# Block-causal mask of the MLA scores moved from a PE matmul to a VectorE write in PSUM, with the mask table and constant setup reduced to match

A Trainium2 kernel in raw Bass, reviewed for correctness before it was run.

## The reference

~~~python
import jax, jax.numpy as jnp
from jax import lax
import numpy as np
D_MODEL = 2048
BATCH = 1
SEQ = 512
DEPTH = 1
CHUNK = 64
WINDOW = 128
WINDOW_CHUNKS = WINDOW // CHUNK
ROPE_THETA = 10000.0
EPS = 1e-6
Q_BLOCK = 128
MASK_VALUE = -1e30
A_HEADS = 16
A_KV_HEADS = 2
A_HEAD_DIM = 64
A_WIDTH = A_HEADS * A_HEAD_DIM
B_HEADS = 8
B_Q_LORA = 512
B_KV_LORA = 256
B_NOPE = 128
B_ROPE = 64
B_V = 128
B_WIDTH = B_HEADS * B_V
MIX_WIDTH = A_WIDTH + B_WIDTH
A_Q_COLS = A_WIDTH
A_K_COLS = A_KV_HEADS * A_HEAD_DIM
A_V_COLS = A_KV_HEADS * A_HEAD_DIM
A_G_COLS = A_WIDTH
B_CQ_COLS = B_Q_LORA
B_CKV_COLS = B_KV_LORA
B_KR_COLS = B_ROPE
B_G_COLS = B_WIDTH
IN_COLS = A_Q_COLS + A_K_COLS + A_V_COLS + A_G_COLS + B_CQ_COLS + B_CKV_COLS + B_KR_COLS + B_G_COLS
kernel_name = "hybrid_swa_sink_mla_gated_block"
def rms_norm(x, w):
    xf = x.astype(jnp.float32)
    y = xf * lax.rsqrt(jnp.mean(xf * xf, axis=-1, keepdims=True) + EPS)
    return (y * w.astype(jnp.float32)).astype(x.dtype)
def rope_tables(positions, dim):
    inv_freq = 1.0 / (ROPE_THETA ** (jnp.arange(0, dim, 2, dtype=jnp.float32) / dim))
    ang = positions.astype(jnp.float32)[:, None] * inv_freq[None, :]
    return jnp.cos(ang), jnp.sin(ang)
def apply_rope(t, cos, sin):
    half = t.shape[-1] // 2
    t1, t2 = t[..., :half], t[..., half:]
    c = cos[None, :, None, :].astype(t.dtype)
    s = sin[None, :, None, :].astype(t.dtype)
    return jnp.concatenate([t1 * c - t2 * s, t2 * c + t1 * s], axis=-1)
def split_columns(h):
    sizes = [A_Q_COLS, A_K_COLS, A_V_COLS, A_G_COLS, B_CQ_COLS, B_CKV_COLS, B_KR_COLS, B_G_COLS]
    offs = [int(o) for o in np.cumsum(sizes)[:-1]]
    return jnp.split(h, offs, axis=-1)
def swa_sink_attention(q, k, v, sinks):
    bsz, seq = q.shape[0], q.shape[1]
    n_chunks = seq // CHUNK
    groups = A_HEADS // A_KV_HEADS
    qc = q.reshape(bsz, n_chunks, CHUNK, A_KV_HEADS, groups, A_HEAD_DIM)
    def band(t):
        tc = t.reshape(bsz, n_chunks, CHUNK, A_KV_HEADS, A_HEAD_DIM)
        shifted = [jnp.pad(tc, ((0, 0), (j, 0), (0, 0), (0, 0), (0, 0)))[:, :n_chunks]
                   for j in range(WINDOW_CHUNKS - 1, -1, -1)]
        return jnp.concatenate(shifted, axis=2)
    kb, vb = band(k), band(v)
    scale = A_HEAD_DIM ** -0.5
    scores = jnp.einsum('bcqhgd,bckhd->bhgcqk', qc, kb).astype(jnp.float32) * scale
    chunk_idx = jnp.arange(n_chunks)[:, None]
    back = (WINDOW_CHUNKS - 1) - jnp.arange(WINDOW_CHUNKS * CHUNK)[None, :] // CHUNK
    valid = (chunk_idx - back) >= 0
    scores = jnp.where(valid[None, None, None, :, None, :], scores, MASK_VALUE)
    sink = jnp.broadcast_to(
        sinks.astype(jnp.float32).reshape(A_KV_HEADS, groups)[None, :, :, None, None, None],
        scores.shape[:-1] + (1,))
    probs = jax.nn.softmax(jnp.concatenate([scores, sink], axis=-1), axis=-1)[..., :-1]
    out = jnp.einsum('bhgcqk,bckhd->bcqhgd', probs.astype(v.dtype), vb)
    return out.reshape(bsz, seq, A_WIDTH)
def mla_attention(q_nope, q_rope, k_nope, k_rope, v):
    bsz, seq = q_nope.shape[0], q_nope.shape[1]
    n_blocks = seq // Q_BLOCK
    scale = (B_NOPE + B_ROPE) ** -0.5
    k_chunk = jnp.arange(seq) // CHUNK
    def to_blocks(t):
        return jnp.moveaxis(t.reshape((bsz, n_blocks, Q_BLOCK) + t.shape[2:]), 1, 0)
    def one_block(args):
        qn, qr, blk = args
        s = (jnp.einsum('bqhd,bkhd->bhqk', qn, k_nope)
             + jnp.einsum('bqhd,bkd->bhqk', qr, k_rope)).astype(jnp.float32) * scale
        q_chunk = (blk * Q_BLOCK + jnp.arange(Q_BLOCK)) // CHUNK
        allowed = k_chunk[None, :] <= q_chunk[:, None]
        s = jnp.where(allowed[None, None], s, MASK_VALUE)
        p = jax.nn.softmax(s, axis=-1)
        return jnp.einsum('bhqk,bkhd->bqhd', p.astype(v.dtype), v)
    out = lax.map(one_block, (to_blocks(q_nope), to_blocks(q_rope), jnp.arange(n_blocks)))
    out = jnp.moveaxis(out, 0, 1)
    return out.reshape(bsz, seq, B_WIDTH)
def setup_inputs(seed: int = 0) -> dict:
    key = jax.random.key(seed)
    ks = jax.random.split(key, 10)
    f32 = jnp.float32
    x = jax.random.normal(ks[0], (BATCH, SEQ, D_MODEL), f32)
    norm_in_w = 1.0 + 0.02 * jax.random.normal(ks[1], (D_MODEL,), f32)
    w_in = jax.random.normal(ks[2], (D_MODEL, IN_COLS), f32) * D_MODEL ** -0.5
    sinks_a = jax.random.normal(ks[3], (A_HEADS,), f32)
    q_a_norm_w = 1.0 + 0.02 * jax.random.normal(ks[4], (B_Q_LORA,), f32)
    w_q_b = jax.random.normal(ks[5], (B_Q_LORA, B_HEADS * (B_NOPE + B_ROPE)), f32) * B_Q_LORA ** -0.5
    kv_a_norm_w = 1.0 + 0.02 * jax.random.normal(ks[6], (B_KV_LORA,), f32)
    w_kv_b = jax.random.normal(ks[7], (B_KV_LORA, B_HEADS * (B_NOPE + B_V)), f32) * B_KV_LORA ** -0.5
    w_out = jax.random.normal(ks[8], (MIX_WIDTH, D_MODEL), f32) * MIX_WIDTH ** -0.5
    final_norm_w = 1.0 + 0.02 * jax.random.normal(ks[9], (D_MODEL,), f32)
    return {"x": x, "norm_in_w": norm_in_w, "w_in": w_in, "sinks_a": sinks_a,
            "q_a_norm_w": q_a_norm_w, "w_q_b": w_q_b, "kv_a_norm_w": kv_a_norm_w,
            "w_kv_b": w_kv_b, "w_out": w_out, "final_norm_w": final_norm_w}
def reference(x, norm_in_w, w_in, sinks_a, q_a_norm_w, w_q_b, kv_a_norm_w, w_kv_b, w_out, final_norm_w):
    bsz, seq = x.shape[0], x.shape[1]
    positions = jnp.arange(seq, dtype=jnp.int32)
    cos_a, sin_a = rope_tables(positions, A_HEAD_DIM)
    cos_b, sin_b = rope_tables(positions, B_ROPE)
    for _ in range(DEPTH):
        h = rms_norm(x, norm_in_w)
        proj = jnp.einsum('bsd,dc->bsc', h, w_in)
        a_q, a_k, a_v, a_g, b_cq, b_ckv, b_kr, b_g = split_columns(proj)
        qa = apply_rope(a_q.reshape(bsz, seq, A_HEADS, A_HEAD_DIM), cos_a, sin_a)
        ka = apply_rope(a_k.reshape(bsz, seq, A_KV_HEADS, A_HEAD_DIM), cos_a, sin_a)
        va = a_v.reshape(bsz, seq, A_KV_HEADS, A_HEAD_DIM)
        out_a = swa_sink_attention(qa, ka, va, sinks_a) * jax.nn.silu(a_g)
        qb = jnp.einsum('bsr,rc->bsc', rms_norm(b_cq, q_a_norm_w), w_q_b)
        qb = qb.reshape(bsz, seq, B_HEADS, B_NOPE + B_ROPE)
        qb_nope = qb[..., :B_NOPE]
        qb_rope = apply_rope(qb[..., B_NOPE:], cos_b, sin_b)
        kvb = jnp.einsum('bsr,rc->bsc', rms_norm(b_ckv, kv_a_norm_w), w_kv_b)
        kvb = kvb.reshape(bsz, seq, B_HEADS, B_NOPE + B_V)
        kb_nope, vb = kvb[..., :B_NOPE], kvb[..., B_NOPE:]
        kb_rope = apply_rope(b_kr[:, :, None, :], cos_b, sin_b)[:, :, 0, :]
        out_b = mla_attention(qb_nope, qb_rope, kb_nope, kb_rope, vb) * jax.nn.silu(b_g)
        mixed = jnp.concatenate([out_a, out_b], axis=-1)
        x = x + jnp.einsum('bsc,cd->bsd', mixed, w_out)
    return rms_norm(x, final_norm_w)
_drawn_inputs = setup_inputs
def setup_inputs(seed=0):
    import zlib
    import numpy as np
    out = dict(_drawn_inputs(seed))
    spreads = {}
    factors = {'norm_in_w': 8.0,
     'sinks_a': 8.0,
     'q_a_norm_w': 8.0,
     'kv_a_norm_w': 8.0,
     'final_norm_w': 2.786}
    for name, (base, spread) in spreads.items():
        noise = np.random.default_rng([zlib.crc32(name.encode()), seed]).standard_normal(out[name].shape)
        drawn = base * np.exp(spread * noise) if base else spread * noise
        out[name] = __import__('jax').numpy.asarray(drawn.astype(out[name].dtype))
    for name, factor in factors.items():
        out[name] = (out[name] * factor).astype(out[name].dtype)
    return out
~~~

## The kernel before

This version passed the check below.

Parts that the change does not touch are left out, as marked.

~~~python
from contextlib import ExitStack
import concourse.bass as bass
import numpy as np
from concourse import mybir
ALU = mybir.AluOpType
ACT = mybir.ActivationFunctionType
AX = mybir.AxisListType
F32 = mybir.dt.float32
F32R = mybir.dt.float32r
BF16 = mybir.dt.bfloat16
P = 128
D_MODEL, SEQ = 2048, 512
CHUNK = 64
EPS = 1e-6
MASK_VALUE = -1e30
A_HEADS, A_KV_HEADS, A_DIM = 16, 2, 64
B_HEADS, B_NOPE, B_ROPE, B_V = 8, 128, 64, 128
Q_LORA, KV_LORA = 512, 256
A_SCALE = A_DIM ** -0.5
B_SCALE = (B_NOPE + B_ROPE) ** -0.5
K_IN = D_MODEL // P
TOK = SEQ // P
A_TILES = A_HEADS * A_DIM // P
B_TILES = B_HEADS * B_V // P
MIX_TILES = A_TILES + B_TILES
CQ_T, CKV_T = Q_LORA // P, KV_LORA // P
CE = 1024
# ... lines 28 to 30 left out
KR_AT = 6
QA_LAST = 13
SPLIT_A_AT = QA0 + 14
# ... lines 34 to 37 left out
CHUNKS = WO0 + 32
RAW, HL = 2, 4
XS = 4
WARM = 14
AHEAD = 3
T_CQ, T_KR, T_QA, T_GT = 4, 8, 9, 17
T_PB = T_GT + 16
PAIRS = B_HEADS // 2
PB_TILES = 7
A_QUADS, A_CHUNKS = 4, SEQ // CHUNK
AT_SCORES = [{4: 0, 7: 1, 9: 2, 12: 3}] + [{2: 0, 5: 1, 8: 2, 11: 3}] * 3
AT_TRANSPOSE = [{7: 0, 9: 1, 12: 2, 14: 3}] + [{5: 0, 8: 1, 11: 2, 14: 3}] * 3
AT_PV = [{9: 0, 11: 1, 14: 2, 16: 3}] + [{7: 0, 10: 1, 13: 2, 16: 3}] * 3
Q_SPLIT_AT, GATED_AT = 13, 1
LATENT_AT = {9: 0, 10: 1, 12: 2, 13: 3}
B_STEPS = ("S0 F S1 L F T0 S2 F T1 S3 F T2 S4 F T3 S5 F S6 F V0 T4 S7 F T5 F T6 F T7 F").split()
B_PIECES = [((4, (0, 1)),), ((4, (2, 3)),), ((5, (0, 1)),), ((5, (2, 3)),), ((0, (0, 1)),), ((6, (0, 1)),), ((6, (2, 3)),),
            ((3, (0, 1)),), ((1, (0, 1)),), ((2, (0, 1)),), ()]
CHUNK_OF_TILE = (0, 2, 2, 0, 0, 1, 1)
TILE_ORDER = (4, 5, 0, 6, 3, 1, 2)
TILE_POS = {j: n for n, j in enumerate(TILE_ORDER)}
SPLIT = {j: n for n, j in enumerate(j for j in TILE_ORDER if j != 4)}
B_SPLITS, B_OWN_SPLITS = {4: 5, 5: 0, 6: 6, 8: 3}, [{0: (1,), 1: (2,)}, {0: (1,), 1: (2,)}, {0: (1,), 1: (2,)}, {0: (1, 2)}]
B_CHUNKS = [{1: (5,), 3: (6,), 10: (7,)}, {1: (8,), 3: (9,), 10: (10,)}, {1: (11,), 3: (12,), 10: (13,)},
            {1: (14,), 2: (15,), 4: (16,), 7: (17,), 9: (18,)}]
B_ROTARY = [{3: (0, 1), 4: (2,), 5: (3,), 6: (4,), 7: (5,)}] + [{2: (0, 1), 3: (2,), 4: (3,), 5: (4,), 6: (5,)}] * 3
B_ROTARY_FIRST, B_ROTARY_SECOND, B_ROTARY_HIGH = 8, 1, (0, 1, 1, 0)
B_TAKE = (9, 7, 7, 7)
T_BANK = (6, 6, 7, 6, 6, 6, 5, 6)
M_AT = {2: 2, 4: 3, 5: 4, 7: 5, 9: 6}
OUT_PIECES = [2, 1, 1, 1, 1, 1, 2, 2, 2, 1, 2]
def build(nc, w_stream, x_t, x_nat, gains, final_w, tables, out):
    with ExitStack() as ctx:
        def sem(name):
            return ctx.enter_context(nc.semaphore(name))
        def bank(name):
            return ctx.enter_context(nc.psum_tensor(name, [P, 512], F32))
        base = (nc.sbuf_base + 31) // 32 * 32
        place = [base]
        def at(name, shape, dt, offset):
            return nc.alloc_sbuf_tensor_at(name, shape, dt, offset=offset)
        def region(nbytes):
            start = place[0]
            place[0] += (nbytes + 31) // 32 * 32
            return start
        r_x = region(2 * K_IN * SEQ * 4)
        x_hi = at("x_hi", [P, K_IN, SEQ], F32R, r_x)
        x_lo = at("x_lo", [P, K_IN, SEQ], F32R, r_x + K_IN * SEQ * 4)
        KB = 1024
# ... lines 87 to 90 left out
        b_tmp = at("b_tmp", [P, 2, SEQ], F32, r_x + 28 * KB)
        r_mixed = region(MIX_TILES * SEQ * 4)
        mixed = at("mixed", [P, MIX_TILES, SEQ], F32, r_mixed)
        w_raw = at("w_raw", [P, RAW, CE], F32, region(RAW * CE * 4))
        w_hi = at("w_hi", [P, HL, CE], F32R, region(HL * CE * 4))
        w_lo = at("w_lo", [P, HL, CE], F32R, region(HL * CE * 4))
        gain = at("gain", [P, 38], F32, region(38 * 4))
        g_in, g_q, g_kv, sinks = gain[:, 0:16], gain[:, 16:20], gain[:, 20:22], gain[:, 22:38]
        neg_sinks = at("neg_sinks", [P, A_HEADS], F32, region(64))
        eps = at("eps", [P, 1], F32, region(4))
        preloaded = at("preloaded", [P, 1], F32, region(4))
        ident = at("ident", [P, P], F32, region(512))
        ones = at("ones", [P, P], F32, region(512))
        fold = at("fold", [P, P], F32, region(512))
        r_sums = region(512)
        ones_r = at("ones_r", [P, P], F32R, r_sums)
        fold_r = at("fold_r", [P, P], F32R, r_sums)
        ident_bf = at("ident_bf", [P, P], BF16, region(256))
        mask_bf = at("mask_bf", [P, 2, 2, CHUNK], BF16, region(512))
        st_a = at("st_a", [P, 2, 6, 4], F32, region(192))
        st_b = at("st_b", [P, 4, 4], F32, region(64))
        sumsq = at("sumsq", [P, TOK, 4], F32, region(64))
        fin = at("fin", [P, TOK, 3], F32, region(48))
        rstd = at("rstd", [P, SEQ], F32, region(2048))
        r_rot = region(4096)
        cos_r = at("cos_r", [P, SEQ], F32, r_rot)
        sin_r = at("sin_r", [P, SEQ], F32, r_rot + 2048)
        gate_tmp = at("gate_tmp", [P, 2, SEQ], F32, r_rot)
        cos_b = [at("cos_b0", [P, SEQ], F32, r_x + 48 * KB), at("cos_b", [P, SEQ], F32, r_rot)]
        sin_b = [at("sin_b0", [P, SEQ], F32, r_x + 50 * KB), at("sin_b", [P, SEQ], F32, r_rot + 2048)]
        r_ckv = region(8192)
        ckv_hi = at("ckv_hi", [P, CKV_T, SEQ], F32R, r_ckv)
        ckv_lo = at("ckv_lo", [P, CKV_T, SEQ], F32R, r_ckv + 4096)
        fw = at("fw", [P, D_MODEL], F32, r_ckv)
        r_cq = region(8192)
        cq = at("cq", [P, CQ_T, SEQ], F32, r_cq)
        kr_hi = at("kr_hi", [P, SEQ], F32R, region(2048))
        kr_lo = at("kr_lo", [P, SEQ], F32R, region(2048))
        r_tmp = region(6144)
        t1 = at("t1", [P, SEQ], F32, r_tmp)
        t2 = at("t2", [P, SEQ], F32, r_tmp + 2048)
        t3 = at("t3", [P, SEQ], F32, r_tmp + 4096)
        t1_r, t2_r, t3_r = (at(f"t{n + 1}_r", [P, SEQ], F32R, r_tmp + 2048 * n) for n in range(3))
        r4 = region(36 * KB)
        xs = at("xs", [P, 2, CE], F32, r4)
        sq = at("sq", [P, 2, CE], F32, r4 + 8 * KB)
# ... lines 137 to 139 left out
        ckv = at("ckv", [P, CKV_T, SEQ], F32, r4 + 20 * KB)
        v_t = at("v_t", [P, CHUNK + SEQ], F32, r4 + 24 * KB)
        qs = at("qs", [P, 2, A_CHUNKS, 2, CHUNK], F32R, r4)
        ks_hi = at("ks_hi", [P, CHUNK + SEQ], F32R, r4 + 8 * KB)
        ks_lo = at("ks_lo", [P, CHUNK + SEQ], F32R, r4 + 8 * KB + 2304)
        va = at("va", [P, A_CHUNKS, 2, A_DIM], F32R, r4 + 12 * KB + 512)
        pa = at("pa", [P, 2, 4, P], F32, r4 + 16 * KB + 512)
        o_low = at("o_low", [P, 2, 2, CHUNK], F32, r4 + 20 * KB + 512)
        pta_hi = at("pta_hi", [P, SEQ], F32R, r4 + 21 * KB + 512)
        pta_lo = at("pta_lo", [P, SEQ], F32R, r4 + 23 * KB + 512)
        k_dup = at("k_dup", [P, A_KV_HEADS, SEQ], F32, r4 + 26 * KB + 512)
        v_f = at("v_f", [P, A_CHUNKS, P], F32, r4 + 30 * KB + 512)
        qn_hi, qn_lo, kn_hi, kn_lo, qr, vb_hi, vb_lo = ([] for _ in range(7))
        for par, r in enumerate((r_x, r4)):
            for n, (kept, name) in enumerate(((qn_hi, "qn_hi"), (qn_lo, "qn_lo"), (kn_hi, "kn_hi"), (kn_lo, "kn_lo"), (qr, "qr"))):
                kept.append(at(f"{name}{par}", [P, 2, SEQ], F32R, r + 4 * KB * n))
            vb_hi.append(at(f"vb_hi{par}", [P, TOK, 2 * P], F32R, r + 20 * KB))
            vb_lo.append(at(f"vb_lo{par}", [P, TOK, 2 * P], F32R, r + 24 * KB))
        pb = at("pb", [P, 4, SEQ], F32, r4 + 28 * KB)
        m_at = [r_cq, r_x, r_x + 8 * KB, r_x + 16 * KB, r_x + 32 * KB, r_x + 40 * KB, r_x + 24 * KB, r_x + 48 * KB]
# ... lines 160 to 163 left out
        y_gained = at("y_gained", [P, SEQ], F32, r4 + 34 * KB)
        fin_t = at("fin_t", [P, 4], F32, region(16))
        HALF, BY_ACT = SEQ // 2, 896
        assert place[0] <= nc.sbuf_usable_end, place[0]
        xs_at = [xs[:, 0, :], xs[:, 1, :]] + [mixed[:, 2 * i:2 * i + 2, :].rearrange("p a b -> p (a b)") for i in range(2)]
        sq_at = [acc[:, :], sq[:, 0, :], sq[:, 1, :]] + [mixed[:, 2 * i:2 * i + 2, :].rearrange("p a b -> p (a b)") for i in range(2, 7)]
        B = [bank(f"bank{i}") for i in range(8)]
        def turned(w):
            u, n = w % 8, P * (w % 4 + 1)
            return B[T_BANK[u]][:, 0:n]
        w_landed = [sem(f"w_landed{i}") for i in range(RAW)]
        w_hi_ready, w_lo_ready, w_used = sem("w_hi_ready"), sem("w_lo_ready"), sem("w_used")
        x_landed = [sem(f"x_landed{i}") for i in range(XS)]
        x_first, x_hi_ready, x_lo_ready, x_squared, x_summed = sem("x_first"), sem("x_hi_ready"), sem("x_lo_ready"), sem("x_squared"), sem("x_summed")
        gains_landed, tables_landed, rot_landed = sem("gains_landed"), sem("tables_landed"), sem("rot_landed")
        fold_landed, kr_folded = sem("fold_landed"), sem("kr_folded")
        y0_landed, y_landed = sem("y0_landed"), sem("y_landed")
        consts_set = sem("consts_set")
        norm_hi, norm_sum, norm_total, norm_root, norm_recip = sem("norm_hi"), sem("norm_sum"), sem("norm_total"), sem("norm_root"), sem("norm_recip")
        proj_done, proj_evac, gate_evac = sem("proj_done"), sem("proj_evac"), sem("gate_evac")
        rotated, lat_scaled, lat_hi, lat_lo = sem("rotated"), sem("lat_scaled"), sem("lat_hi"), sem("lat_lo")
        v_turned, v_kept, squares = sem("v_turned"), sem("v_kept"), sem("squares")
        a_zeroed, a_q_hi, a_q_lo, a_kv_hi, a_kv_lo = sem("a_zeroed"), sem("a_q_hi"), sem("a_q_lo"), sem("a_kv_hi"), sem("a_kv_lo")
        a_scores, a_max, a_shift, a_exp, a_recip, a_probs = sem("a_scores"), sem("a_max"), sem("a_shift"), sem("a_exp"), sem("a_recip"), sem("a_probs")
        a_low = sem("a_low")
        a_turned, a_pt_hi, a_pt_lo, a_pv, a_out = sem("a_turned"), sem("a_pt_hi"), sem("a_pt_lo"), sem("a_pv"), sem("a_out")
        gate_silu, gated = sem("gate_silu"), sem("gated")
        cqs_split, b_hi, b_lo = sem("cqs_split"), sem("b_hi"), sem("b_lo")
        b_rot_evac, b_rot, b_rot_hi, b_rot_lo = sem("b_rot_evac"), sem("b_rot"), sem("b_rot_hi"), sem("b_rot_lo")
        b_scores, b_max, b_exp, b_recip, b_probs = sem("b_scores"), sem("b_max"), sem("b_exp"), sem("b_recip"), sem("b_probs")
        b_turned, b_pt_hi, b_pt_lo, b_pv, b_out = sem("b_turned"), sem("b_pt_hi"), sem("b_pt_lo"), sem("b_pv"), sem("b_out")
        m_hi, m_lo, m_lo_pool = sem("m_hi"), sem("m_lo"), sem("m_lo_pool")
        o_done, o_evac, o_squared, o_gained, o_sum, o_total, o_root = sem("o_done"), sem("o_evac"), sem("o_squared"), sem("o_gained"), sem("o_sum"), sem("o_total"), sem("o_root")
        o_recip, o_scaled, o_scaled_act, stored = sem("o_recip"), sem("o_scaled"), sem("o_scaled_act"), sem("stored")
        block = ctx.enter_context(nc.Block())
        @block.sync
        def _(sp):
            for j in range(8):
                if j >= RAW:
                    sp.wait_ge(w_lo_ready, j - 1)
                sp.dma_start(w_raw[:, j % RAW, :], w_stream[j, :, :]).then_inc(w_landed[j % RAW], 16)
                if j >= XS:
                    sp.wait_ge(x_lo_ready, j - XS + 1)
                    sp.wait_ge(x_squared, j - XS + 1)
                sp.dma_start(xs_at[j % XS], x_t[j, :, :]).then_inc(x_landed[j % XS], 16)
            with sp.Fori(0, (CHUNKS - 8) // RAW) as i:
                for s in range(RAW):
                    sp.wait_ge(w_lo_ready, RAW * i + (7 + s))
# ... lines 212 to 224 left out
        def _(pool):
# ... lines 226 to 229 left out
            def b_tile_low(p, j):
                n, par = 6 * p + SPLIT[j], p % 2
                pool.wait_ge(b_hi, n + 1)
                src = b_tmp[:, n % 2, :]
                if j in (1, 2):
                    dst, hi = vb_lo[par][:, 2 * j - 2:2 * j, :], vb_hi[par][:, 2 * j - 2:2 * j, :]
                    src = src.rearrange("p (a b) -> p a b", a=2)
                else:
                    dst, hi = (kn_lo, kn_hi) if j in (0, 3) else (qn_lo, qn_hi)
                    dst, hi = dst[par][:, j in (3, 6), :], hi[par][:, j in (3, 6), :]
                pool.tensor_tensor(dst, src, hi.bitcast(F32), ALU.subtract).then_inc(b_lo, 1)
            def mixed_low(j):
                pool.wait_ge(m_hi, j + 1)
# ... lines 243 to 293 left out
        def _(act):
# ... lines 295 to 311 left out
            def preload(func):
                act.activation(preloaded[:, :], eps[:, :], func)
            act.wait_ge(consts_set, 1)
            preload(ACT.Copy)
            high_part(0, 0)
# ... lines 317 to 325 left out
            def root(n, total, width):
                act.wait_ge(norm_total, n)
                act.wait_ge(consts_set, 1)
                act.activation(t2[:, :], total, ACT.Sqrt, bias=eps[:, :], scale=1.0 / width).then_inc(norm_root, 1)
            def a_split_k(t):
                act.wait_ge(a_scores, 4 * t)
                act.activation(ks_hi[:, CHUNK:], k_dup[:, t // 2, :], ACT.Copy).then_inc(a_kv_hi, 1)
            def a_split_v(t):
                act.wait_ge(a_pv, 4 * t + 1)
# ... lines 335 to 386 left out
            for t in range(4):
# ... lines 388 to 412 left out
                for ct in range(4):
                    act.wait_ge(gate_evac, 4 * t + (TOK + ct + 1))
                    dst = gate_tmp[:, ct, :] if ct < 2 else mixed[:, 2 * t + A_TILES + ct - 2, :]
                    act.activation(dst, dst, ACT.Silu).then_inc(gate_silu, 1)
            def b_rotary_high(p, h):
                own = slice(64 * h, 64 * h + 64)
                act.wait_ge(b_rot, p + 1)
                act.activation(qr[p % 2][own, h, :], t3[own, :], ACT.Copy, scale=B_SCALE).then_inc(b_rot_hi, 1)
            def b_tile_high(p, j):
# ... lines 422 to 430 left out
                else:
                    dst, src = {0: kn_hi, 3: kn_hi, 5: qn_hi, 6: qn_hi}[j][par][:, {0: 0, 3: 1, 5: 0, 6: 1}[j], :], bk[:, :]
                act.activation(dst, src, ACT.Copy, scale=scale).then_inc(b_hi, 1)
            def b_expo(w):
                u = w % 8
                n = P * (u % 4 + 1)
                act.wait_ge(b_max, w + 1)
                act.activation(B[4 + u % 2][:, 0:n], B[4 + u % 2][:, 0:n], ACT.Exp, bias=st_b[:, u % 4, 0:1],
                               accum_out=st_b[:, u % 4, 2:3]).then_inc(b_exp, 1)
            def b_pt_high(w):
                i = w % 4
# ... lines 442 to 446 left out
            def mixed_high(j):
                if j == 0:
                    act.wait_ge(lat_lo, 2 + CQ_T)
                elif j < 3:
                    act.wait_ge(b_scores, 24)
                elif j == 3 or j == 6:
                    act.wait_ge(b_pv, 7)
# ... lines 454 to 507 left out
            def out_squares(n):
                for t in range(TOK):
                    act.wait_ge(o_evac, 4 * n + (t + 5))
                    act.wait_ge(o_squared, 4 * n + (t + 1))
                    act.activation(junk[:, :], y[:, t, bass.ds(SEQ * n, SEQ)], ACT.Square, accum_out=sumsq[:, t, bass.ds(n, 1)]).then_inc(o_squared, 1)
            act.sem_inc(o_squared, 1)
            for s in range(4, 8):
                c = WO0 + AHEAD + s
# ... lines 516 to 533 left out
            act.wait_ge(o_evac, 12 + 3 + 5)
            act.wait_ge(o_squared, 12 + 3 + 1)
            act.activation(junk[:, 0:HALF], y[:, 3, 3 * SEQ:3 * SEQ + HALF], ACT.Square, accum_out=fin_t[:, 0:1]).then_inc(o_squared, 1)
            act.wait_ge(o_squared, 12 + 3 + 2)
            act.wait_ge(o_sum, 4)
            act.activation(fin_t[:, 3:4], fin_t[:, 0:1], ACT.Identity, bias=fin_t[:, 2:3], scale=1.0 / D_MODEL).then_inc(o_squared, 1)
            act.wait_ge(o_squared, 12 + 3 + 3)
            act.wait_ge(o_sum, 5)
            act.activation(fin[:, 3, 1:2], fin_t[:, 1:2], ACT.Sqrt, bias=fin_t[:, 3:4], scale=1.0 / D_MODEL).then_inc(o_root, 1)
            act.wait_ge(o_recip, 4)
            act.wait_ge(o_gained, 12)
            act.activation(y[:, 3, 0:BY_ACT], y[:, 3, 0:BY_ACT], ACT.Copy, scale=fin[:, 3, 2:3]).then_inc(o_scaled_act, 1)
            act.wait_ge(o_scaled_act, 4)
            act.dma_start(out[0, P * 3:, 0:BY_ACT], y[:, 3, 0:BY_ACT]).then_inc(stored, 16)
        @block.vector
        def _(dve):
            dve.memset(eps[:, :], EPS).then_inc(consts_set, 1)
            dve.memset(ones[:, :], 1.0).then_inc(consts_set, 1)
            dve.memset(mask_bf[:, :, :, :], 0.0).then_inc(consts_set, 1)
            dve.wait_ge(consts_set, 3)
            dve.memset(mask_bf[:, 0, :, :], MASK_VALUE)
            dve.memset(v_t[:, 0:CHUNK], 0.0)
            dve.memset(mask_bf[0:64, 1, :, :], MASK_VALUE).then_inc(consts_set, 1)
            dve.sem_inc(a_pt_lo, 1)
            dve.sem_inc(a_out, 1)
            dve.sem_inc(b_pt_lo, 1)
            dve.sem_inc(b_out, 1)
            dve.sem_inc(o_evac, 4)
            dve.wait_ge(gains_landed, 16)
            dve.tensor_scalar(neg_sinks[:, :], sinks, -1.0, None, ALU.mult).then_inc(consts_set, 1)
            def w_low(c):
                dve.wait_ge(w_hi_ready, c + 1)
                dve.tensor_tensor(w_lo[:, c % HL, :], w_raw[:, c % RAW, :], w_hi[:, c % HL, :].bitcast(F32), ALU.subtract).then_inc(w_lo_ready, 1)
            def x_sum(i):
                dve.wait_ge(x_squared, i + 1)
                if i >= 2:
                    dve.wait_ge(x_summed, i - 1)
                dve.tensor_tensor(acc[:, :], acc[:, :], sq_at[i], ALU.add).then_inc(x_summed, 1)
            for j in range(8):
                w_low(j)
                for h in range(2):
# ... lines 575 to 585 left out
            dve.wait_ge(tables_landed, 48)
            dve.tensor_copy(ident_bf[:, :], ident[:, :]).then_inc(consts_set, 1)
            dve.wait_ge(x_summed, 7)
            dve.tensor_copy(ones_r[:, :], ones[:, :])
# ... lines 590 to 599 left out
            dve.tensor_tensor(cos_r[:, :], cos_r[:, :], rstd[:, :], ALU.mult)
            dve.tensor_tensor(sin_r[:, :], sin_r[:, :], rstd[:, :], ALU.mult).then_inc(consts_set, 1)
            dve.wait_ge(consts_set, 7)
            def rotate_terms(src, cos, sin, count, evac=proj_evac):
                dve.tensor_tensor(t1[:, :], src[:, :], cos[:, :], ALU.mult)
# ... lines 605 to 615 left out
            dve.wait_ge(proj_done, 2)
            dve.tensor_tensor(v_t[:, CHUNK:], B[1][:, :], rstd[:, :], ALU.mult).then_inc(proj_evac, 1)
            for j in range(CKV_T):
                dve.wait_ge(proj_done, 3 + j)
# ... lines 620 to 667 left out
            dve.memset(ks_hi[:, 0:CHUNK].bitcast(F32), 0.0)
            dve.memset(ks_lo[:, 0:CHUNK].bitcast(F32), 0.0).then_inc(a_zeroed, 1)
            dve.sem_inc(gate_evac, 4)
            def turn_queries(m):
# ... lines 672 to 708 left out
            def a_split_k(t):
                dve.wait_ge(a_kv_hi, t + 1)
                dve.tensor_tensor(ks_lo[:, CHUNK:], k_dup[:, t // 2, :], ks_hi[:, CHUNK:].bitcast(F32), ALU.subtract).then_inc(a_kv_lo, 1)
            def a_split_v(t):
                dve.wait_ge(a_kv_hi, t + 2)
# ... lines 714 to 716 left out
            def a_split_q(t):
                for e in range(2):
                    h, o = slice(64 * e, 64 * e + 64), slice(64 - 64 * e, 128 - 64 * e)
                    dve.wait_ge(a_q_hi, 2 * t + e + 1)
                    ins = dve.tensor_tensor(qs[o, :, :, e, :], mixed[h, 2 * t:2 * t + 2, :].rearrange("p m (c q) -> p m c q", q=CHUNK),
                                            qs[h, :, :, e, :].bitcast(F32), ALU.subtract)
                ins.then_inc(a_q_lo, 1)
# ... lines 724 to 734 left out
            for t in range(4):
# ... lines 736 to 760 left out
                for ct in range(4):
                    dve.wait_ge(proj_done, 4 * t + (T_GT + ct + 1))
                    if ct < 2 and t > 0:
                        dve.wait_ge(gated, 2 * t)
                    dst = gate_tmp[:, ct, :] if ct < 2 else mixed[:, 2 * t + A_TILES + ct - 2, :]
                    dve.tensor_tensor(dst, B[ct][:, :], rstd[:, :], ALU.mult).then_inc(gate_evac, 1)
                    if ct == 1:
                        a_take(t, AT_PV[t][16])
# ... lines 769 to 783 left out
            def b_tile_low(j):
                par, bk = 0, B[TILE_POS[j] % 4]
                dve.wait_ge(b_hi, SPLIT[j] + 1)
                if j >= 5:
                    hi, lo = qn_hi[0][:, j - 5, :], qn_lo[0][:, j - 5, :]
                    dve.scalar_tensor_tensor(out=lo, in0=bk[:, :], scalar=B_SCALE, op0=ALU.mult, in1=hi.bitcast(F32), op1=ALU.subtract)\
                        .then_inc(b_lo, 1)
                    return
                if j in (1, 2):
                    dst, hi, src = vb_lo[par][:, 2 * j - 2:2 * j, :], vb_hi[par][:, 2 * j - 2:2 * j, :], bk[:, :].rearrange("p (a b) -> p a b", a=2)
                else:
                    dst, hi, src = kn_lo[par][:, j // 3, :], kn_hi[par][:, j // 3, :], bk[:, :]
                dve.tensor_tensor(dst, src, hi.bitcast(F32), ALU.subtract).then_inc(b_lo, 1)
            def b_rotary_low(p, h):
                own, other = slice(64 * h, 64 * h + 64), slice(64 - 64 * h, 128 - 64 * h)
                dve.wait_ge(b_rot_hi, 2 * p + h + 1)
                dve.scalar_tensor_tensor(out=qr[p % 2][other, h, :], in0=t3[own, :], scalar=B_SCALE, op0=ALU.mult,
                                         in1=qr[p % 2][own, h, :].bitcast(F32), op1=ALU.subtract).then_inc(b_rot_lo, 1)
            def b_maxima(w):
                u = w % 8
                n = P * (u % 4 + 1)
                dve.wait_ge(b_scores, w + 1)
                dve.reduce_max(st_b[:, u % 4, 0:1], B[4 + u % 2][:, 0:n], AX.X, negate=True).then_inc(b_max, 1)
            def b_normalise(w):
                u = w % 8
                n = P * (u % 4 + 1)
                dve.wait_ge(b_exp, w + 1)
                dve.reciprocal(st_b[:, u % 4, 3:4], st_b[:, u % 4, 2:3]).then_inc(b_recip, 1)
                dve.wait_ge(b_recip, w + 1)
                dve.wait_ge(b_turned, w + 1)
                dve.tensor_scalar(pb[:, u % 4, 0:n], B[4 + u % 2][:, 0:n], st_b[:, u % 4, 3:4], None, ALU.mult).then_inc(b_probs, 1)
            def b_pt_low(w):
                i = w % 4
                dve.wait_ge(b_pt_hi, w + 1)
                dve.tensor_tensor(ptb_lo[:, 0:i + 1, P * i:P * i + P], turned(w).rearrange("p (a b) -> p a b", a=i + 1),
                                  ptb_hi[:, 0:i + 1, P * i:P * i + P].bitcast(F32), ALU.subtract).then_inc(b_pt_lo, 1)
            def b_take(head):
                dve.wait_ge(b_pv, head + 2)
                m = mixed[:, A_TILES + head, :]
                dve.tensor_tensor(m, B[7][:, :], m, ALU.mult).then_inc(b_out, 1)
            for part in range(6):
# ... lines 825 to 920 left out
        def _(pe):
            def three(dst, ah, al, bh, bl, start, stop, frees_chunk=False):
                ins = pe.matmul(dst, ah, bh, start=start, stop=False)
                if frees_chunk:
# ... lines 925 to 935 left out
            def rotary_key(half):
                for n in range(8):
                    k, both = 8 * half + n, w_hi[:, (KR0 + half) % HL, P * n:P * n + P]
                    ins = pe.matmul(B[4][:, :], both, x_hi[:, k, :], start=k == 0, stop=False)
                    if n == 0:
                        ins.then_inc(w_used, 1)
                    ins = pe.matmul(B[4][:, :], both, x_lo[:, k, :], start=False, stop=k == K_IN - 1)
                if half == 1:
                    ins.then_inc(proj_done, 1)
            pe.sem_inc(a_turned, 2)
            pe.sem_inc(a_pv, 1)
            pe.sem_inc(b_turned, 4)
            pe.sem_inc(b_pv, 1)
            pe.wait_ge(consts_set, 2)
            for n in range(WARM):
                if n == 12:
                    pe.wait_ge(w_hi_ready, 1)
                pe.matmul(B[7][:, 0:P], ones[:, :], ones[:, :], start=True, stop=True)
            for k in range(2):
                if k == 0:
# ... lines 956 to 958 left out
                for ct in range(4):
                    o = SEQ * k + P * ct
                    pe.matmul(B[ct][:, :], w_hi[:, 0, o:o + P], x_hi[:, k, :], start=k == 0, stop=False)
                if k == 0:
                    pe.wait_ge(w_lo_ready, 1)
                for ct in range(4):
                    o = SEQ * k + P * ct
                    pe.matmul(B[ct][:, :], w_lo[:, 0, o:o + P], x_hi[:, k, :], start=False, stop=False)
            pe.wait_ge(x_lo_ready, 1)
            for k in range(2):
                for ct in range(4):
                    o = SEQ * k + P * ct
                    pe.matmul(B[ct][:, :], w_hi[:, 0, o:o + P], x_lo[:, k, :], start=False, stop=False)
            for s in range(1, 8):
                pe.wait_ge(w_lo_ready, KV0 + s + 1)
                pe.wait_ge(x_lo_ready, s + 1)
                for ct in range(4):
                    columns(KV0 + s, (0, 1, 2, 3), (ct,), (2 * s, 2 * s + 1), ct == 0)
            pe.wait_ge(consts_set, 2)
            def added(bk, table, hi, lo):
                pe.matmul(bk[:, :], table[:, :], hi[:, :], start=True, stop=False)
                return pe.matmul(bk[:, :], table[:, :], lo[:, :], start=False, stop=True)
            pe.wait_ge(norm_sum, 1)
            added(B[7], ones_r, t2_r, t3_r).then_inc(norm_total, 1)
# ... lines 983 to 988 left out
            for s in range(QA_LAST):
# ... lines 990 to 1011 left out
                if s == 3:
                    pe.wait_ge(proj_evac, T_KR)
                    pe.wait_ge(tables_landed, 48)
                    for c in range(A_CHUNKS):
                        ins = pe.transpose(B[6 + c // 4][:, P * (c % 4):P * (c % 4) + P], v_t[:, CHUNK * c:CHUNK * c + P], ident[:, :])
                    ins.then_inc(v_turned, 1)
                    pe.wait_ge(norm_sum, 2)
# ... lines 1019 to 1025 left out
                        pe.wait_ge(w_lo_ready, c + 1)
                    columns(c, (4, 5, 6, 7), (ct,), (2 * (s % 8), 2 * (s % 8) + 1), ct == (0 if s == QA_LAST else 3))
            pe.wait_ge(proj_evac, T_QA + 4)
            def a_score(t, u):
                slot = u % 2
                if t > 0 or u >= 2:
                    pe.wait_ge(a_probs, A_QUADS * t + u - 1)
                if t == 0 and u < 2:
                    pe.wait_ge(proj_evac, T_QA + 5 + u)
                for c in range(2):
                    keys = slice(CHUNK * (2 * u + c), CHUNK * (2 * u + c) + P)
                    for m in range(2):
                        dst = B[4 + slot][:, P * (2 * c + m):P * (2 * c + m) + P]
                        q = qs[:, m, 2 * u + c, :, :].rearrange("p e q -> p (e q)")
                        pe.matmul(dst, q, ks_hi[:, keys], start=c == 0 and m == 0, stop=False)
                        ins = pe.matmul(dst, q, ks_lo[:, keys], start=False, stop=u > 0 and c == 1 and m == 1)
                if u == 0:
                    none = B[4 + slot][:, 0:2 * P].rearrange("p (m b) -> p m b", m=2)[:, :, 0:CHUNK]
                    ins = pe.matmul(none, ident_bf[:, :], mask_bf[:, 0, :, :], start=False, stop=True)
                ins.then_inc(a_scores, 1)
            def a_transpose(t, u):
                slot = u % 2
                pe.wait_ge(a_probs, A_QUADS * t + u + 1)
                pe.wait_ge(a_pt_lo, A_QUADS * t + u + 1)
                if t == 0 and u == 0:
                    pe.wait_ge(proj_evac, T_QA + 7)
                for k in range(4):
                    ins = pe.transpose(B[6][:, P * k:P * k + P], pa[:, slot, k, :], ident[:, :])
                ins.then_inc(a_turned, 1)
            def a_product(t, i):
                pe.wait_ge(a_pt_lo, A_QUADS * t + i + 2)
                pe.wait_ge(a_out, A_QUADS * t + i + 1)
                if t == 0 and i == 0:
                    pe.wait_ge(proj_evac, T_QA + 8)
                if i == 0:
                    pe.wait_ge(a_kv_lo, t // 2 * 2 + 2)
                for c in range(2):
                    v, of_chunk = va[:, 2 * i + c, :, :].rearrange("p a b -> p (a b)"), slice(2 * P * c, 2 * P * c + 2 * P)
                    pe.matmul(B[7][:, of_chunk], v, pta_hi[:, of_chunk], start=c == 0, stop=False)
                    ins = pe.matmul(B[7][:, of_chunk], v, pta_lo[:, of_chunk], start=False, stop=c == 1)
                ins.then_inc(a_pv, 1)
            pe.wait_ge(consts_set, 6)
            for t in range(4):
                for hf in range(16):
# ... lines 1070 to 1098 left out
            def b_project(p, j, ks):
# ... lines 1100 to 1107 left out
                if j in (1, 2):
                    for tt in range(2):
                        tok = 2 * (j - 1) + tt
                        for k in ks:
                            o = 256 * k
                            ins = three(bk[:, 256 * tt:256 * tt + 256], ckv_hi[:, k, P * tok:P * tok + P], ckv_lo[:, k, P * tok:P * tok + P],
                                        w_hi[:, slot, o:o + 256], w_lo[:, slot, o:o + 256], k == 0, k == CKV_T - 1,
                                        2 if j == 1 and tt == 0 and k == 0 else 0)
                else:
                    rhs_hi, rhs_lo = (ckv_hi, ckv_lo) if j < 4 else (cqs_hi, cqs_lo)
                    step = P if j == 4 else 2 * P
                    for k in ks:
                        o = step * k + (P if j in (3, 6) else 0) + (SEQ if j in (0, 3) else 0)
                        if p == 0 and j == 4:
                            pe.wait_ge(lat_lo, 3 + k)
                        ins = three(bk[:, :], w_hi[:, slot, o:o + P], w_lo[:, slot, o:o + P], rhs_hi[:, k, :], rhs_lo[:, k, :],
                                    k == 0, last and k == ks[-1], k == 0 and j == 4)
                if last:
                    ins.then_inc(proj_done, 1)
            def b_score(w):
                h, i, par = w % 8 // 4, w % 4, w // 8 % 2
                n = P * (i + 1)
                if w >= 2:
                    pe.wait_ge(b_probs, w - 1)
                if w % 8 == 1 and w > 1:
                    pe.wait_ge(b_pt_lo, w - 1)
                if i == 0:
                    pe.wait_ge(b_rot_lo, 2 * (w // 8) + h + 1)
                    pe.wait_ge(b_lo, 6 * (w // 8) + (2, 4)[h])
                dst = B[4 + w % 2][:, 0:n]
                q = slice(P * i, P * i + P)
                pe.matmul(dst, qr[par][:, h, q], kr_hi[:, 0:n], start=True, stop=False)
                pe.matmul(dst, qr[par][:, h, q], kr_lo[:, 0:n], start=False, stop=False)
                three(dst, qn_hi[par][:, h, q], qn_lo[par][:, h, q], kn_hi[par][:, h, 0:n], kn_lo[par][:, h, 0:n], False, False)
                pe.matmul(B[4 + w % 2][:, n - CHUNK:n], ident_bf[:, :], mask_bf[:, 1, 0, :], start=False, stop=True).then_inc(b_scores, 1)
            def b_transpose(w):
                pe.wait_ge(b_probs, w + 1)
                if T_BANK[w % 8] == 5:
                    pe.wait_ge(b_probs, w + 2)
                elif T_BANK[w % 8] == 7:
                    pe.wait_ge(b_out, w // 4 + 1)
                    pe.wait_ge(a_out, 17)
                elif w > 0 and T_BANK[(w - 1) % 8] != 6:
                    pe.wait_ge(b_pt_lo, w)
                else:
                    pe.wait_ge(b_pt_lo, w + 1)
                for kt in range(w % 4 + 1):
                    ins = pe.transpose(turned(w)[:, P * kt:P * kt + P], pb[:, w % 4, P * kt:P * kt + P], ident[:, :])
                ins.then_inc(b_turned, 1)
            def b_product(head):
                h, par = head % 2, head // 2 % 2
                pe.wait_ge(b_pt_lo, 4 * head + 5)
                pe.wait_ge(b_out, head + 1)
                if head % 2 == 0:
                    pe.wait_ge(b_lo, 6 * (head // 2) + 6)
                for kt in range(TOK):
                    v = slice(P * h, P * h + P)
                    ins = three(B[7][:, P * kt:SEQ], vb_hi[par][:, kt, v], vb_lo[par][:, kt, v],
                                ptb_hi[:, kt, P * kt:SEQ], ptb_lo[:, kt, P * kt:SEQ], kt == 0, kt == TOK - 1)
                ins.then_inc(b_pv, 1)
# ... lines 1168 to 1172 left out
            def out_rows(n, s, t, frees_chunk):
                slot = (WO0 + s) % HL
                for kk in range(2):
                    ins = three(B[t][:, :], mx_hi[s][:, kk, P * t:P * t + P], mx_lo[s][:, kk, P * t:P * t + P],
                                w_hi[:, slot, SEQ * kk:SEQ * kk + SEQ], w_lo[:, slot, SEQ * kk:SEQ * kk + SEQ],
                                s == 0 and kk == 0, s == 7 and kk == 1, frees_chunk and kk == 0)
# ... lines 1179 to 1257 left out
def rotary_tables():
# ... lines 1259 to 1265 left out
    fold = np.tile(np.eye(P // 2), (2, 2))
    return np.ascontiguousarray(np.concatenate([np.eye(P), cos, sin, fold], axis=1).astype(np.float32))
def kernel(x, norm_in_w, w_in, sinks_a, q_a_norm_w, w_q_b, kv_a_norm_w, w_kv_b, w_out, final_norm_w):
# ... lines 1269 to 1283 left out
    args = [nc.dram_tensor(name, a.shape, mybir.dt.from_np(a.dtype), kind="ExternalInput").ap() for name, a in arrays.items()]
    args.append(nc.dram_tensor("out", (1, SEQ, D_MODEL), F32, kind="ExternalOutput").ap())
# ... lines 1286 to 1289 left out
~~~

## The change

The latent-attention scores no longer get their mask from an extra bf16 identity matmul on the PE. VectorE instead writes `MASK_VALUE` straight into the 64 × 64 corner of the score bank that the first query chunk may not see, just before the row maximum. The score group now ends with the last of its three split products. The mask table shrinks to the one all-masked block that the sliding-window part still needs, and the constant setup is shortened while the later `consts_set` counts stay the same.

~~~diff
--- before.py
+++ after.py
@@ -105,9 +105,9 @@
         r_sums = region(512)
         ones_r = at("ones_r", [P, P], F32R, r_sums)
         fold_r = at("fold_r", [P, P], F32R, r_sums)
         ident_bf = at("ident_bf", [P, P], BF16, region(256))
-        mask_bf = at("mask_bf", [P, 2, 2, CHUNK], BF16, region(512))
+        mask_bf = at("mask_bf", [P, 2, CHUNK], BF16, region(256))
         st_a = at("st_a", [P, 2, 6, 4], F32, region(192))
         st_b = at("st_b", [P, 4, 4], F32, region(64))
         sumsq = at("sumsq", [P, TOK, 4], F32, region(64))
         fin = at("fin", [P, TOK, 3], F32, region(48))
@@ -189,9 +189,9 @@
         a_turned, a_pt_hi, a_pt_lo, a_pv, a_out = sem("a_turned"), sem("a_pt_hi"), sem("a_pt_lo"), sem("a_pv"), sem("a_out")
         gate_silu, gated = sem("gate_silu"), sem("gated")
         cqs_split, b_hi, b_lo = sem("cqs_split"), sem("b_hi"), sem("b_lo")
         b_rot_evac, b_rot, b_rot_hi, b_rot_lo = sem("b_rot_evac"), sem("b_rot"), sem("b_rot_hi"), sem("b_rot_lo")
-        b_scores, b_max, b_exp, b_recip, b_probs = sem("b_scores"), sem("b_max"), sem("b_exp"), sem("b_recip"), sem("b_probs")
+        b_scores, b_masked, b_max, b_exp, b_recip, b_probs = sem("b_scores"), sem("b_masked"), sem("b_max"), sem("b_exp"), sem("b_recip"), sem("b_probs")
         b_turned, b_pt_hi, b_pt_lo, b_pv, b_out = sem("b_turned"), sem("b_pt_hi"), sem("b_pt_lo"), sem("b_pv"), sem("b_out")
         m_hi, m_lo, m_lo_pool = sem("m_hi"), sem("m_lo"), sem("m_lo_pool")
         o_done, o_evac, o_squared, o_gained, o_sum, o_total, o_root = sem("o_done"), sem("o_evac"), sem("o_squared"), sem("o_gained"), sem("o_sum"), sem("o_total"), sem("o_root")
         o_recip, o_scaled, o_scaled_act, stored = sem("o_recip"), sem("o_scaled"), sem("o_scaled_act"), sem("stored")
@@ -548,13 +548,11 @@
         @block.vector
         def _(dve):
             dve.memset(eps[:, :], EPS).then_inc(consts_set, 1)
             dve.memset(ones[:, :], 1.0).then_inc(consts_set, 1)
-            dve.memset(mask_bf[:, :, :, :], 0.0).then_inc(consts_set, 1)
-            dve.wait_ge(consts_set, 3)
-            dve.memset(mask_bf[:, 0, :, :], MASK_VALUE)
+            dve.memset(mask_bf[:, :, :], MASK_VALUE).then_inc(consts_set, 1)
             dve.memset(v_t[:, 0:CHUNK], 0.0)
-            dve.memset(mask_bf[0:64, 1, :, :], MASK_VALUE).then_inc(consts_set, 1)
+            dve.sem_inc(consts_set, 1)
             dve.sem_inc(a_pt_lo, 1)
             dve.sem_inc(a_out, 1)
             dve.sem_inc(b_pt_lo, 1)
             dve.sem_inc(b_out, 1)
@@ -802,8 +800,10 @@
             def b_maxima(w):
                 u = w % 8
                 n = P * (u % 4 + 1)
                 dve.wait_ge(b_scores, w + 1)
+                dve.memset(B[4 + u % 2][0:CHUNK, n - CHUNK:n], MASK_VALUE).then_inc(b_masked, 1)
+                dve.wait_ge(b_masked, w + 1)
                 dve.reduce_max(st_b[:, u % 4, 0:1], B[4 + u % 2][:, 0:n], AX.X, negate=True).then_inc(b_max, 1)
             def b_normalise(w):
                 u = w % 8
                 n = P * (u % 4 + 1)
@@ -1040,9 +1040,9 @@
                         pe.matmul(dst, q, ks_hi[:, keys], start=c == 0 and m == 0, stop=False)
                         ins = pe.matmul(dst, q, ks_lo[:, keys], start=False, stop=u > 0 and c == 1 and m == 1)
                 if u == 0:
                     none = B[4 + slot][:, 0:2 * P].rearrange("p (m b) -> p m b", m=2)[:, :, 0:CHUNK]
-                    ins = pe.matmul(none, ident_bf[:, :], mask_bf[:, 0, :, :], start=False, stop=True)
+                    ins = pe.matmul(none, ident_bf[:, :], mask_bf[:, :, :], start=False, stop=True)
                 ins.then_inc(a_scores, 1)
             def a_transpose(t, u):
                 slot = u % 2
                 pe.wait_ge(a_probs, A_QUADS * t + u + 1)
@@ -1137,10 +1137,9 @@
                 dst = B[4 + w % 2][:, 0:n]
                 q = slice(P * i, P * i + P)
                 pe.matmul(dst, qr[par][:, h, q], kr_hi[:, 0:n], start=True, stop=False)
                 pe.matmul(dst, qr[par][:, h, q], kr_lo[:, 0:n], start=False, stop=False)
-                three(dst, qn_hi[par][:, h, q], qn_lo[par][:, h, q], kn_hi[par][:, h, 0:n], kn_lo[par][:, h, 0:n], False, False)
-                pe.matmul(B[4 + w % 2][:, n - CHUNK:n], ident_bf[:, :], mask_bf[:, 1, 0, :], start=False, stop=True).then_inc(b_scores, 1)
+                three(dst, qn_hi[par][:, h, q], qn_lo[par][:, h, q], kn_hi[par][:, h, 0:n], kn_lo[par][:, h, 0:n], False, True).then_inc(b_scores, 1)
             def b_transpose(w):
                 pe.wait_ge(b_probs, w + 1)
                 if T_BANK[w % 8] == 5:
                     pe.wait_ge(b_probs, w + 2)
~~~

## The check

The check is the build for the chip, then a run in the instruction-level simulator with its race detector on. The run must end, and the outputs must be finite and agree with the reference within bounds. The ways it can end:

A. it passes
B. a data race: two accesses to the same memory (SBUF, PSUM or DRAM) that nothing orders, a PSUM bank conflict among them
C. a semaphore race: a wait that different increments can meet, or an increment or clear that is not ordered with a wait and can change what the wait sees
D. deadlock or hang: instructions wait on each other for ever, whether the build finds the cycle, the simulator stops, or the run times out
E. NaN or inf turns up in an output or on the way
F. wrong values: finite, but they differ from the reference by more than the check allows
G. a read of memory that was never written or still holds another tile's data, or an access out of bounds
H. the build refuses the kernel: no space, an operand or instruction that the hardware rules do not allow, or a check of the builder such as low-precision accumulation
I. the chip stops the program with an error

## The review, before the run

**Mask geometry.** Query block `i` covers keys `0:n`, with n = 128(i+1). Rows 0–63 are chunk 2i and may see keys up to 128i+64 = n−64. The memset on `[0:CHUNK, n - CHUNK:n]` therefore covers exactly what the old table's rows 0–63 covered. At least 64 keys stay open per row, so the maximum is finite and the masked exponentials are 0. Safe.

**PSUM group.** `three(..., False, True)` puts stop on its last matmul over all of `dst`. Its return value is used as an instruction elsewhere (`ins = three(...)`, `ins.then_inc(b_pv, 1)`). The next score in the bank opens with `start=True`, so the VectorE write cannot leak into a later sum. The bank is F32, a 4-byte dtype, as this VectorE write to PSUM needs. Safe.

**Score banks 4 and 5.**
- The memset follows `dve.wait_ge(b_scores, w + 1)`, and PE's next score goes to the other bank.
- Reuse of the bank waits on `b_probs` ≥ w−1, the normalise of w−2.
- The transpose at w%8 = 6 in bank 5 waits on `b_probs` ≥ w+2. The score at w%8 = 1 waits on `b_pt_lo` ≥ w−1; for w = 9 that is 8, the initial credit plus seven low parts.
- ACT's `Exp` still waits on `b_max`.

No bank conflict found.

**`b_masked`.** One increment per `w`, and `dve.wait_ge(b_masked, w + 1)` orders the memset before `reduce_max` on the same engine. Counts match.

**Shapes and space.** `mask_bf[:, :, :]` is [128, 2, 64] and `none` is [128, 2, 64]. The SBUF region shrinks by 256 bytes and stays 32-aligned. One more semaphore is harmless.

**`v_t` memset.** It has no increment of its own. PE reads `v_t` after `proj_evac` ≥ 8, which comes from later VectorE work. The old code relied on the same in-order completion. Safe.

**`consts_set`, the least trusted place.** Before, four engine completions raised it: eps, ones, the zeroed mask and the last mask write. `dve.wait_ge(consts_set, 3)` also stopped the sequencer in the middle. Now three memsets carry `then_inc`, the `v_t` memset carries none, and `dve.sem_inc(consts_set, 1)` follows with no wait or drain before it.

A bare `sem_inc` belongs to the sequencer. The Trainium skill's "PSUM — Partial Sum Buffer" says that the sequencer only waits for earlier instructions to be dispatched, not to complete. It adds that a trailing increment is therefore no completion signal. The four memsets fit in VectorE's 8-deep queue, so the increment can land first, or between any two of the memset increments.

Working the values:
- ACT's `act.wait_ge(consts_set, 1)` is meant for eps. The bare increment alone can meet it, and `preload` then reads `eps` too early.
- PE's `pe.wait_ge(consts_set, 2)` is meant for eps and ones. Eps plus the bare increment also meets it, and the warm-up matmul then reads `ones[:, :]` while it is being written.
- The wait for 6 is unaffected, since the first six increments are all needed and the seventh follows them.

So low-valued waits can be met by different increments. The other visible `sem_inc` calls (`a_pt_lo`, `gate_evac`, `o_squared`, `a_turned` and more) appear to be opening credits, placed before the engine increments of their semaphore, so they give no cover for this one. `.then_inc(consts_set, 1)` on the `v_t` memset would have kept the count ordered.

If the detector treats a sequencer increment as completing in order behind the engine's memsets, nothing else here fails. If it separates issue from completion, as the same-engine waits on `b_recip` and `b_masked` suggest, it should report the semaphore first. A data race or an unwritten read on `eps` or `ones` would be the alternative report.

Chances: A 36%, B 7%, C 48%, D 1%, E 1%, F 2%, G 3%, H 2%, I 0%.

Forecast: C

## The result

The version failed with a semaphore race.

~~~text
SemaphoreRace: PE (I-2704) waits for semaphore $121 consts_set >= 2, which can be met by DVE (I-1527) (incremented it to 1), DVE (I-1528) (incremented it to 2) and also by DVE (I-1527) (incremented it to 1), DVE (I-1531) (incremented it to 4): on hardware the wait may pass after either.
~~~

## The repair

A later version passed the same check. Against the failing version:

~~~diff
--- before.py
+++ after.py
@@ -544,20 +544,19 @@
             act.wait_ge(o_gained, 12)
             act.activation(y[:, 3, 0:BY_ACT], y[:, 3, 0:BY_ACT], ACT.Copy, scale=fin[:, 3, 2:3]).then_inc(o_scaled_act, 1)
             act.wait_ge(o_scaled_act, 4)
             act.dma_start(out[0, P * 3:, 0:BY_ACT], y[:, 3, 0:BY_ACT]).then_inc(stored, 16)
         @block.vector
         def _(dve):
             dve.memset(eps[:, :], EPS).then_inc(consts_set, 1)
             dve.memset(ones[:, :], 1.0).then_inc(consts_set, 1)
             dve.memset(mask_bf[:, :, :], MASK_VALUE).then_inc(consts_set, 1)
-            dve.memset(v_t[:, 0:CHUNK], 0.0)
-            dve.sem_inc(consts_set, 1)
+            dve.memset(v_t[:, 0:CHUNK], 0.0).then_inc(consts_set, 1)
             dve.sem_inc(a_pt_lo, 1)
             dve.sem_inc(a_out, 1)
             dve.sem_inc(b_pt_lo, 1)
             dve.sem_inc(b_out, 1)
             dve.sem_inc(o_evac, 4)
             dve.wait_ge(gains_landed, 16)
             dve.tensor_scalar(neg_sinks[:, :], sinks, -1.0, None, ALU.mult).then_inc(consts_set, 1)
             def w_low(c):
                 dve.wait_ge(w_hi_ready, c + 1)
~~~

## Why

The fault is in VectorE's opening setup:

`dve.memset(v_t[:, 0:CHUNK], 0.0)`
`dve.sem_inc(consts_set, 1)`

Before the change, four memsets raised `consts_set` to 4: `eps`, `ones`, the zeroed mask table and the last mask write. Each increment was attached to an engine instruction, so it fired when that instruction completed. The change merges the mask writes into one memset. To keep the later counts (6 and 7) unchanged, it makes up the fourth increment with a bare `sem_inc`.

A bare semaphore increment is handled by the sequencer. The Trainium skill's "PSUM — Partial Sum Buffer" states that the sequencer waits only until earlier instructions are dispatched, so a trailing increment does not signal their completion. No wait or drain stands between the memsets and the `sem_inc`. It is therefore unordered against the three memset increments.

The message follows from this. The instruction numbers fit consecutive numbering in code order: I-1527 fits the `eps` memset, I-1528 the `ones` memset and I-1531 the `sem_inc`. I-1529 and I-1530 would be the mask and `v_t` memsets. PE's `pe.wait_ge(consts_set, 2)` can pass in two ways:

- `eps` gives 1 and `ones` gives 2, which is what the wait is meant for.
- `eps` gives 1 and the bare increment supplies the second count, while `ones` may still be in progress.

The words "incremented it to 4" suggest that the bare increment came fourth in the simulated run. The checker objects to the order that nothing enforces. It does not name I-1529 as an alternative, which fits engine increments of one queue being taken as ordered among themselves.

The repair deletes `dve.sem_inc(consts_set, 1)` and writes `dve.memset(v_t[:, 0:CHUNK], 0.0).then_inc(consts_set, 1)`. The total is still 4 before `neg_sinks`, so no wait value has to move. Every one of the first four counts is again the completion of a VectorE instruction in program order, so the value 2 implies that `eps` and `ones` are done. This cures the cause and does not merely silence the check: the unordered increment is gone. It also gives the `v_t` memset a completion signal of its own.

Nothing else differs in the repair. The VectorE write of `MASK_VALUE` into the score bank, the `b_masked` semaphore, the score group ending on `three(..., False, True)` and the smaller `mask_bf` all remain in the version that passed, so none of them is at fault. The other bare increments right after the setup (`a_pt_lo`, `a_out`, `b_pt_lo`, `b_out`, `o_evac`) also remain.

Two things stay open. Two visible PE lines read `pe.wait_ge(consts_set, 2)`, and the number I-2704 alone does not say which is meant. The one before the warm-up loop is likelier, because the second follows waits on `w_lo_ready`, which VectorE raises after this setup. The message also does not show whether ACT's `act.wait_ge(consts_set, 1)` would have been reported next.

## On a chip

By the skill's PSUM page the early pass is possible on a chip too, since a sequencer increment can land before the memsets complete. ACT's `root` also reads `eps` after a wait for 1, but it first waits on `norm_total`, which follows later VectorE work. In the lines shown, the other work that reads `eps` or `ones` behind the early waits is the warm-up matmuls into `B[7]`, which a later `start=True` group overwrites, and ACT's `preload`, which writes `preloaded`; so wrong output is not evident from this code. No chip run is shown.

## The review in hindsight

The forecast was right, and the review named both the line and the mechanism. The deciding step was to ask what kind of instruction carries each increment: three memsets with `then_inc`, then a `sem_inc` "with no wait or drain before it". Working the wait for 2, it wrote "Eps plus the bare increment also meets it", which is the second pair in the tool's message.

It also separated this `sem_inc` from the other visible ones by their role as opening credits, and the repaired version, which keeps those, passed.

The alternative it named, a data race or an unwritten read on `eps` or `ones`, is not what the tool reported.

## What to carry to other kernels

When an edit removes an instruction that carried an increment, look for another engine instruction of the same queue to carry the missing count, and check for each wait that the work it stands for still completes before the count that lets it pass. A bare `sem_inc` placed after engine increments of the same semaphore, with no wait or drain before it, keeps the total but not the order. For each semaphore that mixes engine increments and sequencer increments, take every wait and ask which subsets of increments can reach it. A sequencer increment does not by itself show that the instructions before it have completed.
